# A change to a kernel

A Trainium2 kernel in Tile for eight cores. Each change is traced through the code before it is run; then its result is given, and at the end why.

## The inputs

From the reference program:

~~~python
D_MODEL = 1024
BATCH = 1
SEQ = 512
DEPTH = 2
CHUNK = 64
Q_BLOCK = 128
ROPE_THETA = 10000.0
LN_EPS = 1e-5
RMS_EPS = 1e-6
NEG_INF = -1e30
DEEPNORM_ALPHA = (2.0 * DEPTH) ** 0.25
DEEPNORM_BETA = (8.0 * DEPTH) ** -0.25
MLA_HEADS = 8
MLA_Q_RANK = 384
MLA_KV_RANK = 256
MLA_NOPE = 64
MLA_ROPE = 32
MLA_V = 64
REL_HEADS = 4
REL_DIM = 64
REL_BACK_CHUNKS = 8
MAX_REL_DIST = 256
REL_TABLE = (CHUNK - 1) + MAX_REL_DIST + 1
SWA_Q_HEADS = 4
SWA_KV_HEADS = 2
SWA_GROUP = SWA_Q_HEADS // SWA_KV_HEADS
SWA_DIM = 64
SWA_WINDOW = 128
SWA_BACK_CHUNKS = SWA_WINDOW // CHUNK
MIX_WIDTH = MLA_HEADS * MLA_V + REL_HEADS * REL_DIM + SWA_Q_HEADS * SWA_DIM
IN_SPLITS = [
    MLA_Q_RANK, MLA_KV_RANK, MLA_ROPE,
    REL_HEADS * REL_DIM, REL_HEADS * REL_DIM, REL_HEADS * REL_DIM,
    SWA_Q_HEADS * SWA_DIM, SWA_KV_HEADS * SWA_DIM, SWA_KV_HEADS * SWA_DIM,
]
IN_COLS = int(sum(IN_SPLITS))
IN_SPLIT_POINTS = [int(c) for c in np.cumsum(IN_SPLITS)[:-1]]
PEER_HEADS = 8
def setup_float32(seed: int = 0) -> dict:
    key = jax.random.key(0)
    ks = jax.random.split(key, 17)
    n = lambda k, shape: jax.random.normal(k, shape, dtype=jnp.float32)
    dk = MLA_NOPE + MLA_ROPE
    return {
        'x': n(ks[0], (BATCH, SEQ, D_MODEL)),
        'w_in': n(ks[1], (DEPTH, D_MODEL, IN_COLS)) * D_MODEL ** -0.5,
        'mla_q_norm': 1.0 + 0.01 * n(ks[2], (DEPTH, MLA_Q_RANK)),
        'mla_w_uq': n(ks[3], (DEPTH, MLA_Q_RANK, MLA_HEADS * dk)) * MLA_Q_RANK ** -0.5,
        'mla_kv_norm': 1.0 + 0.01 * n(ks[4], (DEPTH, MLA_KV_RANK)),
        'mla_w_ukv': n(ks[5], (DEPTH, MLA_KV_RANK, MLA_HEADS * (MLA_NOPE + MLA_V))) * MLA_KV_RANK ** -0.5,
        'rel_bias': 0.2 * n(ks[6], (DEPTH, REL_HEADS, REL_TABLE)),
        'swa_sinks': 0.5 * n(ks[7], (DEPTH, SWA_Q_HEADS)),
        'w_out': n(ks[8], (DEPTH, MIX_WIDTH, D_MODEL)) * (MIX_WIDTH ** -0.5 * DEEPNORM_BETA),
        'ln1_g': 1.0 + 0.01 * n(ks[9], (DEPTH, D_MODEL)),
        'ln1_b': 0.01 * n(ks[10], (DEPTH, D_MODEL)),
        'peer_wq': n(ks[11], (DEPTH, D_MODEL, PEER_HEADS * PEER_KEY_DIM)) * D_MODEL ** -0.5,
        'peer_keys': n(ks[12], (DEPTH, PEER_HEADS, 2, N_KEYS, PEER_KEY_DIM // 2)) * (PEER_KEY_DIM // 2) ** -0.5,
        'peer_u': n(ks[13], (DEPTH, N_EXPERTS, D_MODEL)) * D_MODEL ** -0.5,
        'peer_v': n(ks[14], (DEPTH, N_EXPERTS, D_MODEL)) * DEEPNORM_BETA,
        'ln2_g': 1.0 + 0.01 * n(ks[15], (DEPTH, D_MODEL)),
        'ln2_b': 0.01 * n(ks[16], (DEPTH, D_MODEL)),
    }
def setup_float32(seed=0):
    import zlib
    import numpy as np
    out = dict(_drawn_inputs(seed))
    spreads = {}
    factors = {'mla_q_norm': 7.369, 'mla_kv_norm': 6.796, 'swa_sinks': 44.267}
    for name, (base, spread) in spreads.items():
        noise = np.random.default_rng([zlib.crc32(name.encode()), seed]).standard_normal(out[name].shape)
        drawn = base * np.exp(spread * noise) if base else spread * noise
        out[name] = __import__('jax').numpy.asarray(drawn.astype(out[name].dtype))
    for name, factor in factors.items():
        out[name] = (out[name] * factor).astype(out[name].dtype)
    return out
def setup_inputs():
    return {k: jnp.asarray(v).astype(jnp.bfloat16) for k, v in setup_float32(0).items()}
~~~

## The kernel

This version passes the check below. Parts that the changes do not touch are left out, as marked.

~~~python
import ml_dtypes
import numpy as np
import concourse.bass as bass
import concourse.tile as tile
from concourse import mybir
from concourse.kernels.custom_comms.mesh import tile_mesh_alltoall_device, tile_mesh_allgather_device
F32 = mybir.dt.float32
F16 = mybir.dt.float16
BF16 = mybir.dt.bfloat16
I32 = mybir.dt.int32
AF = mybir.ActivationFunctionType
OP = mybir.AluOpType
AX = mybir.AxisListType.X
GROUPS = [list(range(8))]
ALPHA = 4.0 ** 0.25
NEG = -1e30
CORES = ("core_a", "core_b", "hbm")
def input_shard_spec():
    return {
        "x": (None, CORES, None),
        "rel_bias": (None, ("core_a", "core_b"), None),
        "swa_sinks": (None, ("core_a", "core_b")),
        "peer_u": (None, CORES, None),
        "peer_v": (None, CORES, None),
    }
def _tables():
    def rope(dim):
        inv = 10000.0 ** (-np.arange(0, dim, 2, dtype=np.float32) / dim)
        ang = np.arange(512, dtype=np.float32)[:, None] * inv[None, :].astype(np.float32)
        return np.cos(ang).astype(np.float32), np.sin(ang).astype(np.float32)
    c64, s64 = rope(64)
    c32, s32 = rope(32)
    tab = np.zeros((8, 128, 4, 64), np.float32)
# ... lines 34 to 58 left out
    ident = np.eye(128, dtype=np.float32)
    anti = ident[::-1].copy()
    slots = [(a, b) for a in range(16) for b in range(16 // (a + 1))]
    code = np.array([a * 16 + b for a, b in slots], np.int32)
    iconst = np.zeros((128, 128 + 200), np.int32)
    iconst[:, 0:128] = np.arange(128)
    iconst[:, 128:328] = np.tile(code, 4)
# ... lines 66 to 71 left out
def kernel(tc, ins, outs):
# ... lines 73 to 78 left out
    V, S, G, T = nc.vector, nc.scalar, nc.gpsimd, nc.tensor
    with (
        tc.tile_pool(name="sb", bufs=1) as sb,
        tc.tile_pool(name="psum", bufs=8, space=bass.MemoryType.PSUM) as psum,
        tc.tile_pool(name="dram", bufs=1, space=bass.MemoryType.DRAM) as dram,
    ):
        def ps(dtype=F32):
            if dtype == BF16:
                return psum.tile([128, 1024], BF16, tag="ps", name="psb")
            return psum.tile([128, 512], F32, tag="ps", name="psf")
        def sbt(shape, dtype, tag, bufs=None):
            return sb.tile(shape, dtype, tag=tag, name=tag, bufs=bufs)
# ... lines 91 to 102 left out
        ident = identf[:]
# ... lines 104 to 107 left out
        onesm = sbt([128, 128], F32, "onesm")
# ... lines 109 to 111 left out
        CG = ((0, 672), (1312, 1952), (672, 1312))
        def load_win(l, groups):
            if l not in w_in:
                w_in[l] = sbt([128, 8, 1952], BF16, "XU"[l])
            v = ins["w_in"][l].rearrange("(k p) n -> p k n", p=128)
            for c0, c1 in groups:
                for h in range(2):
                    eng = nc.scalar if h == 1 and l == 0 and c0 == 0 else nc.sync
                    eng.dma_start(w_in[l][:, 4 * h:4 * h + 4, c0:c1], v[:, 4 * h:4 * h + 4, c0:c1])
# ... lines 121 to 131 left out
        def put_vecs(tag):
            row, n, cols = vec_rows[tag]
            pv = ps(BF16)
            T.transpose(pv[:, 0:n], row[:], fcb[0:n, 0:n])
            V.tensor_copy(cols[:], pv[:, 0:n])
        load_vecs("vr", nc.scalar, (("mla_q_norm", 3), ("mla_kv_norm", 2)))
        load_win(0, CG[0:1])
        pc = sbt([128, 772], F32, "pc")
        nc.sync.dma_start(pc[:, 0:260], percore_d[bass.ds(pid, 1), :, 0:260].rearrange("o p f -> (o p) f"))
        tab = pc[:, 0:256].rearrange("p (a t) -> p a t", a=4)
        cmask = pc[:, 260:772]
        f_rel = pc[:, 256:257]
        f_swa = pc[:, 257:258]
        sinkadd = pc[:, 258:259]
        def vec(nm, l):
            tag, o, w = vec_off[nm]
            return vec_rows[tag][2][:, o + l * w:o + (l + 1) * w]
        sink_sb = sbt([128, 2], F32, "sink")
        sink_b = sbt([128, 2], BF16, "sinkb")
        hank = {}
        def load_bias(l):
            erow = erows[l]
            V.tensor_copy(erow[0:1, 0:64], erow[0:1, 64:65].to_broadcast([1, 64]))
            V.tensor_copy(erow[0:1, 384:640], erow[0:1, 383:384].to_broadcast([1, 256]))
            ed = dram.tile([1, 640], BF16, tag=f"ed{l}", name=f"ed{l}")
            nc.gpsimd.dma_start(ed[:], erow[:])
# ... lines 158 to 161 left out
            hank[l] = xh
        def bias_tile(l):
            pb = ps(BF16)
            for d in range(4):
                T.transpose(pb[:, (3 - d) * 128:(4 - d) * 128], hank[l][:, d, :], antib)
            b = sbt([128, 512], F32, f"bm{l}")
            V.scalar_tensor_tensor(b[:], pb[:, 0:512], f_rel, cmask, op0=OP.mult, op1=OP.add)
            return b
        def after(dst, src):
            G.tensor_copy(dst, src)
        def load_small(l, gate=None):
            pw = sbt([128, 8192], BF16, "PTG")
            uq = pw[:, 4096:6400].rearrange("p (k n) -> p k n", k=3)
            nc.sync.dma_start(uq, ins["mla_w_uq"][l].rearrange("(k p) n -> p k n", p=128))
            ukv = sbt([128, 2, 1024], BF16, "ukv")
            if l == 1:
                after(ukv[0:1, 0, 0:1], gate)
            nc.sync.dma_start(ukv[:], ins["mla_w_ukv"][l].rearrange("(k p) n -> p k n", p=128))
            small_w[l] = (uq, ukv, pw)
# ... lines 181 to 194 left out
        def perm_c(l):
            wp = small_w[l][2][:, 0:3328].rearrange("p (k n) -> p k n", k=8)
            for hf in range(2):
                for q, eng in ((0, V), (1, V), (2, V), (3, V if l == 0 else G)):
                    s6 = w_in[l][:, 2 * q:2 * q + 2, 1440:1824].rearrange("p k (h two f) -> p k h two f", two=2, f=32)
                    d6 = wp[:, 2 * q:2 * q + 2, 0:384].rearrange("p k (h two f) -> p k h two f", two=2, f=32)
                    eng.tensor_copy(d6[:, :, :, hf, :], s6[:, :, :, 1 - hf, :])
        def load_wout(l, gate):
            wo = sbt([128, 8, 1024], BF16, "Y")
            src = ins["w_out"][l]
            if l == 0:
                after(wo[:, 0:2, 0:1].rearrange("p c o -> p (c o)"), gate[:, 0:2])
            nc.sync.dma_start(wo[0:64, :, :], src[0:512, :].rearrange("(c p) n -> p c n", p=64))
            for t in range(2):
                o = 512 + 256 * t
                nc.sync.dma_start(wo[64:128, t::2, :], src[o:o + 256, :].rearrange("(c p) n -> p c n", p=64))
            return wo
        def load_wq(l, gate):
            wq = sbt([128, 8, 1024], BF16, "Y2")
            after(wq[0:1, 0, 0:1], gate)
            nc.sync.dma_start(wq[:], ins["peer_wq"][l].rearrange("(k p) n -> p k n", p=128))
            return wq
        def load_keys(l, gate):
            kr = sbt([128, 8, 128], BF16, "keyraw")
            after(kr[0:1, 0, 0:65:64], gate[:, 0:2])
            for p in range(2):
                nc.sync.dma_start(kr[:, :, p * 64:(p + 1) * 64], ins["peer_keys"][l, :, p, :, :].rearrange("h n d -> n h d"))
            kt = sbt([128, 8, 128], BF16, "keyT")
            pk = ps(BF16)
            for h in range(8):
                T.transpose(pk[:, h * 128:(h + 1) * 128], kr[:, h, :], identb)
            S.copy(kt[:].rearrange("p h n -> p (h n)"), pk[:])
            return kt
        uTs = {}
        big_raw = {}
        def uT_big(l, e0):
            t = sbt([128, 8, 1024], BF16, "Y2")
            for e in range(8):
                big_raw[l, e0 + e] = t[:, e, :]
            for q in range(2):
                if q == 1 and l == 0:
                    return lambda gate: (after(t[0:1, 4, 0:1], gate), nc.sync.dma_start(t[:, 4:8, :], ins["peer_u"][0, 512:1024, :].rearrange("(e p) n -> p e n", p=128)))
                r = (e0 + 4 * q) * 128
                nc.sync.dma_start(t[:, 4 * q:4 * q + 4, :], ins["peer_u"][l, r:r + 512, :].rearrange("(e p) n -> p e n", p=128))
        def uT_chunks(l, ets, engs, gate=None):
            if l > 1:
                return
            if l not in uTs:
                uTs[l] = sbt([128, 8, 2048], BF16, "UX"[l])
            for n, et in enumerate(ets):
                if (l, et) in big_raw:
                    ur = big_raw[l, et]
                else:
                    urt = sbt([128, 1024], BF16, "uraw", bufs=4)
                    if gate is not None:
                        after(urt[0:1, 0:1], gate)
                    nc.sync.dma_start(urt[:], ins["peer_u"][l, et * 128:(et + 1) * 128, :])
                    ur = urt[:]
                pu = ps(BF16)
                for dt in range(8):
                    T.transpose(pu[:, dt * 128:(dt + 1) * 128], ur[:, dt * 128:(dt + 1) * 128], identb)
                dst = uTs[l][:, :, et * 128:(et + 1) * 128]
                src = pu[:].rearrange("p (a b) -> p a b", a=8)
                if engs[n % len(engs)] == "v":
                    V.tensor_copy(dst, src)
                else:
                    S.copy(dst, src)
        def load_v(l, gate):
            vt = sbt([128, 16, 1024], BF16, "XU"[l])
            after(vt[0:1, 0:16:4, 0:1].rearrange("p c o -> p (c o)"), gate)
# ... lines 265 to 267 left out
        def rstd(y, v, tag, n):
            V.tensor_scalar(y[:].bitcast(I32), v[:].bitcast(I32), -0.5, float(0x5F1FFFF9), op0=OP.mult, op1=OP.add)
            t = sbt([128, n], F32, tag)
            c = -0.703952253
            for m in (2.38924456, 3.0 / c ** 2):
                V.tensor_tensor(t[:], y[:], y[:], op=OP.mult)
                V.tensor_tensor(t[:], t[:], v[:], op=OP.mult)
                V.scalar_tensor_tensor(y[:], t[:], -m, y[:], op0=OP.add, op1=OP.mult)
            return -0.5 * c ** 3
        def residual_norm(pieces, g, b):
            z = sbt([128, 8, 64], F32, "z")
            sq = sbt([128, 8, 64], F32, "t0")
            pm = ps()
            n = len(pieces)
            sts = []
            def stat(i):
                T.matmul(pm[:, 0:128], onesm[:], sts[i][:].rearrange("p a t -> p (a t)"), start=i == 0, stop=i == n - 1, skip_group_check=True)
            for i, (a0, a1, write) in enumerate(pieces):
                zi = z[:, a0:a1, :]
                write(zi)
                if i:
                    stat(i - 1)
                st = sbt([128, 2, 64], F32, "lnst", bufs=2)
                sts.append(st)
                S.activation(sq[:, a0:a1, :], zi, AF.Square)
                V.tensor_reduce(st[:, 0, :], zi.rearrange("p a t -> p t a"), axis=AX, op=OP.add)
                V.tensor_reduce(st[:, 1, :], sq[:, a0:a1, :].rearrange("p a t -> p t a"), axis=AX, op=OP.add)
            stat(n - 1)
            mean = sbt([128, 64], F32, "lnmean")
            V.tensor_scalar(mean[:], pm[:, 0:64], 1.0 / 1024, None, op0=OP.mult)
            m2 = sbt([128, 64], F32, "lnm2")
            V.tensor_tensor(m2[:], mean[:], mean[:], op=OP.mult)
            V.scalar_tensor_tensor(m2[:], pm[:, 64:128], 1.0 / 1024, m2[:], op0=OP.mult, op1=OP.subtract)
            r = sbt([128, 64], F32, "lnr")
            V.tensor_scalar(m2[:], m2[:], 1e-5, None, op0=OP.add)
            c = rstd(r, m2, "lnt", 64)
            for eng, a0, a1 in ((G, 5, 8), (V, 0, 5)):
                za = z[:, a0:a1, :]
                eng.tensor_tensor(za, za, mean[:].unsqueeze(1).to_broadcast([128, a1 - a0, 64]), op=OP.subtract)
                eng.tensor_tensor(za, za, g[:, a0:a1].unsqueeze(2).to_broadcast([128, a1 - a0, 64]), op=OP.mult)
            V.scalar_tensor_tensor(z[:], z[:], c, r[:].unsqueeze(1).to_broadcast([128, 8, 64]), op0=OP.mult, op1=OP.mult)
            return z
        def norm_out(z, b, x, X2):
            bb = b.unsqueeze(2).to_broadcast([128, 8, 64])
            V.tensor_tensor(X2[:, 0], z[:], bb, op=OP.add)
            V.tensor_tensor(x[:], z[:], bb, op=OP.add)
            V.tensor_tensor(X2[:, 1], x[:], X2[:, 0], op=OP.subtract)
# ... lines 315 to 329 left out
        big_rest = uT_big(0, 0)
        def warm(n, rhs):
            pw = ps()
            w = rhs.free_size()
            for _ in range(n):
                T.matmul(pw[:, 0:w], identh[:] if rhs.dtype == F16 else identb, rhs, start=True, stop=True)
        load_vecs("vl", nc.gpsimd, (("ln1_g", 8), ("ln1_b", 8), ("ln2_g", 8), ("ln2_b", 8)))
        warm(16, fcb[:, 0:384])
        Vs = sbt([128, 2, 4, 64], F32, "Vs")
# ... lines 339 to 343 left out
        for l in range(2):
            nhl = 1 if l == 0 else 2
            def xrhs(j, k):
                return xb[:, k, :] if l == 0 else X2[:, j, k, :]
# ... lines 348 to 356 left out
            ]
            def inproj(bk):
                plan = plans[bk]
                nj = nhl if bk == 0 else 1
                full = [p for p in plan if p[2] == 128]
                narrow = [p for p in plan if p[2] < 128]
                for part in (full, narrow):
                    for j in range(nj):
                        for k in range(8):
                            for i, (sl, base, m, which, c0) in enumerate(part):
                                lw = (w if which == "w" else wp)[:, k, c0:c0 + m]
                                T.matmul(pbv[bk][base:base + m, sl, :], lw, xrhs(j, k), start=k + i + j == 0 and part is full,
                                         stop=k == 7 and i == len(part) - 1 and j == nj - 1, skip_group_check=True)
            wp = perm_a(l)
            inproj(0)
            uqp = perm_q(l)
            if l == 0:
                put_vecs("vr")
            else:
                perm_c(l)
                inproj(2)
                uT_chunks(1, range(10, 12), "a")
            A = sbt([128, 8, 4, 64], F32, "Z1")
            G.memset(A[96:128, :, 0:2, :], 0.0)
            lg = sbt([128, 5, 64], F32, "hsq")
            sqt = sbt([128, 5, 64], F32, "sqt")
            S.activation(sqt[:], pbv[0][:, 0:5, :], AF.Square)
            V.tensor_tensor(lg[:, 0:3, :], pbv[0][:, 0:3, :], vec("mla_q_norm", l).unsqueeze(2).to_broadcast([128, 3, 64]), op=OP.mult)
            V.tensor_tensor(lg[:, 3:5, :], pbv[0][:, 3:5, :], vec("mla_kv_norm", l).unsqueeze(2).to_broadcast([128, 2, 64]), op=OP.mult)
            L2 = sbt([128, 2, 5, 64], F16, "lat2")
            S.copy(L2[:, 0], lg[:])
            V.tensor_tensor(L2[:, 1], lg[:], L2[:, 0], op=OP.subtract)
            krs = sbt([128, 2, 64], F32, "krs")
            V.tensor_tensor(krs[64:96], pbv[0][64:96, 5:7, :], tab[64:96, 2:4, :], op=OP.mult)
            pn = ps()
            for j in range(3):
                T.matmul(pn[:, 0:64], onesm[:], sqt[:, j, :], start=j == 0, stop=j == 2)
            for j in range(2):
                T.matmul(pn[:, 64:128], onesm[:], sqt[:, 3 + j, :], start=j == 0, stop=j == 1)
            ms = sbt([128, 2, 64], F32, "rms")
            V.tensor_scalar(ms[:, 0, :], pn[:, 0:64], 96.0 / 384, 96e-6, op0=OP.mult, op1=OP.add)
            V.tensor_scalar(ms[:, 1, :], pn[:, 64:128], 1.0 / 256, 1e-6, op0=OP.mult, op1=OP.add)
            rr = sbt([128, 2, 64], F32, "rr")
            c = rstd(rr[:].rearrange("p a t -> p (a t)"), ms[:].rearrange("p a t -> p (a t)"), "rmst", 128)
            V.tensor_scalar(rr[:], rr[:], c, None, op0=OP.mult)
            rq, rkv = rr[:, 0, :], rr[:, 1, :]
            pkv, pq, pqp = ps(), ps(), ps()
            pkv, pq, pqp = [p[:].rearrange("p (h t) -> p h t", h=8) for p in (pkv, pq, pqp)]
            if l == 1:
                inproj(1)
            for h in range(8):
                for j in range(2):
                    for k in range(3):
                        T.matmul(pqp[64:96, h, :], uqp[:, k, h, :], L2[:, j, k, :], start=k + j == 0, stop=k + j == 3)
            for h in range(8):
                for j in range(2):
                    for k in range(3):
                        T.matmul(pq[0:96, h, :], uq[:, k, h * 96:(h + 1) * 96], L2[:, j, k, :], start=k + j == 0, stop=k + j == 3)
            for h in range(8):
                for j in range(2):
                    for k in range(2):
                        T.matmul(pkv[:, h, :], ukv[:, k, h * 128:(h + 1) * 128], L2[:, j, 3 + k, :], start=k + j == 0, stop=k + j == 2)
            if l == 0:
                perm_c(0)
                inproj(2)
                inproj(1)
            else:
                uT_chunks(1, range(12, 14), "a")
            bc8 = lambda ap: ap.unsqueeze(1).to_broadcast([ap.shape[0], 8, 64])
            sw = sbt([128, 6, 64], F32, "sw")
            c2 = lambda a, n: tab[:, a, :].unsqueeze(1).to_broadcast([128, n, 64])
            V.tensor_tensor(sw[:, 0:2, :], pbv[2][:, 0:2, :], c2(0, 2), op=OP.mult)
            V.tensor_tensor(sw[:, 2:4, :], pbv[2][:, 2:4, :], c2(1, 2), op=OP.mult)
            V.tensor_tensor(sw[:, 4, :], pbv[2][:, 5, :], tab[:, 0, :], op=OP.mult)
            V.tensor_tensor(sw[:, 5, :], pbv[2][:, 4, :], tab[:, 1, :], op=OP.mult)
            for rh in range(2):
                rows = slice(64 * rh, 64 * rh + 64)
                G.tensor_tensor(A[0:64, 2 * rh + 1::4, 2, :], sw[rows, 0:2, :], sw[rows, 2:4, :], op=OP.add)
                V.tensor_tensor(A[0:64, 4 * rh + 1:4 * rh + 4:2, 3, :], sw[rows, 4:5, :].to_broadcast([64, 2, 64]), sw[rows, 5:6, :].to_broadcast([64, 2, 64]), op=OP.add)
            G.tensor_tensor(A[64:96, :, 1, :], bc8(krs[64:96, 0, :]), bc8(krs[64:96, 1, :]), op=OP.add)
            for rh in range(2):
                rows = slice(64 * rh, 64 * rh + 64)
                d0 = 2 * rh
                S.copy(A[64:128, 4 * rh + 1:4 * rh + 4:2, 3, :], pbv[2][rows, 6:7, :].to_broadcast([64, 2, 64]))
                S.copy(A[0:64, d0::4, 2, :], pbv[1][rows, 0:2, :])
                S.copy(A[0:64, d0::4, 3, :], pbv[1][rows, 2:4, :])
                S.copy(A[64:128, d0::4, 3, :], pbv[1][rows, 4:6, :])
            cq = sbt([128, 2, 64], F32, "cq")
            V.tensor_tensor(cq[64:96], tab[64:96, 2:4, :], rq[64:96, :].unsqueeze(1).to_broadcast([32, 2, 64]), op=OP.mult)
            tq = sbt([128, 8, 64], F32, "t0")
            tqp = sbt([128, 8, 64], F32, "t1")
            V.tensor_tensor(tqp[64:96], pqp[64:96], bc8(cq[64:96, 1, :]), op=OP.mult)
            V.tensor_tensor(A[0:64, :, 0, :], pq[0:64], bc8(rq[0:64]), op=OP.mult)
            V.tensor_tensor(tq[64:96], pq[64:96], bc8(cq[64:96, 0, :]), op=OP.mult)
            G.tensor_tensor(A[64:96, :, 0, :], tq[64:96], tqp[64:96], op=OP.add)
            V.tensor_tensor(A[0:64, :, 1, :], pkv[0:64], bc8(rkv[0:64]), op=OP.mult)
            V.tensor_tensor(A[64:128, :, 2, :], pkv[64:128], bc8(rkv[64:128]), op=OP.mult)
            R = sbt([128, 4, 8, 64], F32, "Z2")
            tile_mesh_alltoall_device(tc, R[:], A[:], "R p S s t -> S p s R t", replica_groups=GROUPS)
            Rf = R[:].rearrange("p s r t -> p s (r t)")
            if l == 0:
                G.tensor_scalar(sink_sb[:], sink_b[:], f_swa, sinkadd, op0=OP.mult, op1=OP.add)
            bmt = bias_tile(0) if l == 0 else bm1
            uT_chunks(l, range(0, 4) if l == 0 else range(14, 16), "av")
            if l == 0:
                big_rest(R[0:1, 0, 0, 0:1])
            wo = load_wout(l, R[:, 0, 0, :])
            if l == 1:
                wq = load_wq(1, R[0:1, 0, 0, 0:1])
            uT = uTs[l]
            warm(7 if l == 0 else 12, L2[:].rearrange("p a k t -> p (a k t)")[:, 0:512])
            PTt = sbt([128, 2, 4, 512], F32, "PTG")
            order = [(qt, s) for qt in (3, 2, 1, 0) for s in (1, 0)]
            sps = {}
            def qk(qt, s):
                Lk = 128 * (qt + 1)
                dk = 96 if s == 0 else 64
                qs, ks = (0, 1) if s == 0 else (2, 3)
                p1 = ps()
                tc.keep_in_program_order(T.matmul(p1[:, 0:Lk], Rf[0:dk, qs, qt * 128:(qt + 1) * 128], Rf[0:dk, ks, 0:Lk], start=True, stop=s == 1))
                if s == 0:
                    T.matmul(p1[:, Lk - 64:Lk], mrow[0:1, 0:128], mrow[0:1, 128:192], start=False, stop=True)
                sps[qt, s] = p1
            pin = tc.keep_in_program_order
            Yb = sbt([128, 8, 2, 64], F16, "Yb")
            Pn, nms, pts, pys = {}, {}, {}, {}
            def v_heads(s):
                pt = ps()
                for kt in range(4):
                    pin(T.transpose(pt[:, kt * 128:(kt + 1) * 128], Rf[:, 2 + s, kt * 128:(kt + 1) * 128], ident))
                pin(S.copy(Vs[:, s], pt[:].rearrange("p (k n) -> p k n", k=4)[:, :, 64:128]))
            def soft_max(it):
                qt, s = it
                Lk = 128 * (qt + 1)
                p1 = sps[it]
                P = Pn[it] = sbt([128, 512], F32, "P", bufs=4)
                nm = nms[it] = sbt([128, 4], F32, "nm", bufs=8)
                if s == 0:
                    src = p1
                    pin(V.tensor_reduce(nm[:, 0:1], p1[:, 0:Lk], axis=AX, op=OP.max, negate=True))
                else:
                    src = P
                    pin(V.scalar_tensor_tensor(P[:, 0:Lk], p1[:, 0:Lk], 0.125, bmt[:, 512 - Lk:512], op0=OP.mult, op1=OP.add))
                    pin(V.tensor_reduce(nm[:, 0:1], P[:, 0:Lk], axis=AX, op=OP.max))
                    pin(V.tensor_scalar(nm[:, 0:1], nm[:, 0:1], sink_sb[:, l:l + 1], -1.0, op0=OP.max, op1=OP.mult))
                if s == 1:
                    pin(S.activation(nm[:, 2:3], sink_sb[:, l:l + 1], AF.Exp, bias=nm[:, 0:1]))
                pin(S.activation(P[:, 0:Lk], src[:, 0:Lk], AF.Exp, bias=nm[:, 0:1], accum_out=nm[:, 1:2]))
            def normalise(it):
                qt, s = it
                Lk = 128 * (qt + 1)
                P, nm = Pn[it], nms[it]
                if s == 1:
                    pin(V.tensor_tensor(nm[:, 1:2], nm[:, 1:2], nm[:, 2:3], op=OP.add))
                pin(V.reciprocal(nm[:, 3:4], nm[:, 1:2]))
                pin(G.tensor_scalar(P[:, 0:Lk], P[:, 0:Lk], nm[:, 3:4], 1.0, op0=OP.mult, op1=OP.mult))
            def turn(it):
                qt, s = it
                pt = ps()
                for kt in range(qt + 1):
                    pin(T.transpose(pt[:, kt * 128:(kt + 1) * 128], Pn[it][:, kt * 128:(kt + 1) * 128], ident))
                pts[it] = pt
            def unload(it):
                qt, s = it
                dst = PTt[:, s, 0:qt + 1, qt * 128:(qt + 1) * 128]
                srcp = pts[it][:, 0:128 * (qt + 1)].rearrange("p (k n) -> p k n", n=128)
                pin(V.tensor_copy(dst, srcp) if s == 0 else S.copy(dst, srcp))
            def pv(it):
                qt, s = it
                if qt % 2:
                    pys[s] = ps()
                qc = slice(qt * 128, (qt + 1) * 128)
                for kt in range(qt + 1):
                    pin(T.matmul(pys[s][0:64, qc], Vs[:, s, kt, :], PTt[:, s, kt, qc], start=kt == 0, stop=kt == qt))
            def emit_y(it):
                qt, s = it
                if qt % 2 == 0:
                    rows = slice(64 * s, 64 * s + 64)
                    cs = slice(qt * 128, qt * 128 + 256)
                    rs = slice(2 * qt, 2 * qt + 4)
                    pyv = pys[s][0:64, cs].rearrange("p (r t) -> p r t", t=64)
                    pin(S.copy(Yb[rows, rs, 0, :], pyv))
                    pin(V.tensor_tensor(Yb[rows, rs, 1, :], pyv, Yb[rows, rs, 0, :], op=OP.subtract))
            qk(*order[0])
            for s in range(2):
                v_heads(s)
            for it in order[1:4]:
                qk(*it)
            for i in range(len(order) + 4):
                at = lambda d: order[i - d] if 0 <= i - d < len(order) else None
                if at(0):
                    soft_max(at(0))
                if at(1):
                    normalise(at(1))
                if at(2):
                    turn(at(2))
                if i >= 1 and i + 3 < len(order):
                    qk(*order[i + 3])
                if at(3):
                    unload(at(3))
                if at(3):
                    pv(at(3))
                if at(4):
                    emit_y(at(4))
                if l == 0 and i in (3, 5):
                    uT_chunks(0, [4 + i // 4], "a")
            keyT = load_keys(l, R[0:1, 0, 0, :])
            if l == 0:
                bm1 = bias_tile(1)
                put_vecs("vl")
            Yr = sbt([128, 8, 128], F16, "Yr")
            tile_mesh_alltoall_device(tc, Yr[:], Yb[:].rearrange("p r a t -> p r (a t)"), replica_groups=GROUPS)
            uT_chunks(l, range(6, 8) if l == 0 else [], "av")
            if l == 0:
                wq = load_wq(0, Yb[0:1, 0, 0, 0:1])
            warm(5, Yb[:].rearrange("p r a t -> p (r a t)")[:, 0:512])
            def mix_piece(a0, a1):
                def write(zi):
                    pm = ps()
                    for dt in range(a0, a1):
                        for c in range(8):
                            for j in range(2):
                                T.matmul(pm[:, (dt - a0) * 64:(dt - a0) * 64 + 64], wo[:, c, dt * 128:(dt + 1) * 128], Yr[:, c, j * 64:j * 64 + 64], start=c + j == 0, stop=c + j == 8)
                    V.scalar_tensor_tensor(zi, xT[:, a0:a1, :], ALPHA, pm[:, 0:(a1 - a0) * 64].rearrange("p (a t) -> p a t", t=64), op0=OP.mult, op1=OP.add)
                return (a0, a1, write)
            z = residual_norm([mix_piece(0, 5), mix_piece(5, 8)], vec("ln1_g", l), vec("ln1_b", l))
            x1 = sbt([128, 8, 64], F32, "x1")
            X2 = sbt([128, 2, 8, 64], F16, "X2")
            norm_out(z, vec("ln1_b", l), x1, X2)
            XA = sbt([128, 8, 8, 64], F16, "Z2")
            tile_mesh_allgather_device(tc, XA[:].rearrange("p r k t -> p r (k t)"), X2[:, 0].rearrange("p k t -> p (k t)"), "R p f -> S p R f", replica_groups=GROUPS)
            uT_chunks(l, range(8, 16) if l == 0 else [], "a", R[0:1, 0, 0, 0:1])
            if l == 1:
                warm(18, Yr[:].rearrange("p r f -> p (r f)")[:, 0:512])
            pqh = ps()
            for j in range(2):
                for h in range(8):
                    for k in range(8):
                        T.matmul(pqh[:, h * 64:h * 64 + 64], wq[:, k, h * 128:(h + 1) * 128], X2[:, j, k, :], start=j + h + k == 0, stop=j == 1 and h == 7 and k == 7, skip_group_check=True)
            vt = load_v(l, XA[0:1, 0, 0, 0:4])
            Q2 = sbt([128, 2, 8, 64], F16, "Q2")
            qv = pqh[:].rearrange("p (h t) -> p h t", h=8)
            S.copy(Q2[:, 0], qv)
            V.tensor_tensor(Q2[:, 1], qv, Q2[:, 0], op=OP.subtract)
            act = sbt([128, 16, 512], F16, "Y2")
            hid = {}
            def gemm1_part(et, part):
# ... lines 604 to 610 left out
            def gemm1(ets):
                for et in ets:
                    gemm1_part(et, 0)
                    gemm1_part(et, 1)
# ... lines 615 to 683 left out
            for tb in range(8):
# ... lines 685 to 704 left out
                if tb % 4 == 3:
                    tile_mesh_alltoall_device(tc, Gr[:, hf].rearrange("p r e t -> p r (e t)"), Gm[:, hf, :].rearrange("p (r f) -> p r f", r=8), replica_groups=GROUPS)
            gemm1(range(12, 16))
            for e0, e1 in ((0, 12), (12, 16)):
                for hf in range(2):
                    for et in range(e0, e1):
                        V.tensor_tensor(a5[:, et, hf], a5[:, et, hf], Gr[:, hf, :, et, :], op=OP.mult)
            if l == 0:
                w_in[1] = sbt([128, 8, 1952], BF16, "U")
                after(w_in[1][0:1, 0:8:4, 40:1952:640], Gr[0:1, 1, 0:2, 0, 0:3])
                load_win(1, CG)
                load_small(1, Gr[0:1, 1, 0, 0, 0:1])
            PIECES = ((0, 4), (4, 7), (7, 8))
            Ps = sbt([128, 4096], F16, "Z1")
            Pr = sbt([128, 4096], F16, "Z2")
            pf = None
            def evac(dt, bank, a0, a1):
                dst = Ps[:, a0 * 512:a1 * 512].rearrange("p (r k t) -> p r k t", r=8, t=64)[:, :, dt - a0, :]
                src = bank[:].rearrange("p (r t) -> p r t", r=8)
                if dt % 2 == 0:
                    S.copy(dst, src)
                else:
                    V.tensor_copy(dst, src)
            def send(a0, a1):
                o = slice(a0 * 512, a1 * 512)
                tile_mesh_alltoall_device(tc, Pr[:, o].rearrange("p (r f) -> p r f", r=8), Ps[:, o].rearrange("p (r f) -> p r f", r=8), replica_groups=GROUPS)
            def ffn_piece(a0, a1):
                def write(zi):
                    pf = ps()
                    w64 = (a1 - a0) * 64
                    for r in range(8):
                        T.matmul(pf[:, 0:w64], identh[:], Pr[:, a0 * 512 + r * w64:a0 * 512 + (r + 1) * w64], start=r == 0, stop=r == 7)
                    V.scalar_tensor_tensor(zi, x1[:, a0:a1, :], ALPHA, pf[:, 0:w64].rearrange("p (a t) -> p a t", t=64), op0=OP.mult, op1=OP.add)
                return (a0, a1, write)
# ... lines 739 to 745 left out
            for a0, a1 in PIECES[1:]:
                for dt in range(a0, a1):
                    pd = ps()
                    for et in range(16):
                        T.matmul(pd[:], vt[:, et, dt * 128:(dt + 1) * 128], act[:, et, :], start=et == 0, stop=et == 15)
                    evac(dt, pd, a0, a1)
                send(a0, a1)
            uT_chunks(l + 1, range(0, 4), "av")
            if l == 0:
                uT_big(1, 4)
            last = PIECES[-1][0] * 512
            z = residual_norm([ffn_piece(*p) for p in PIECES], vec("ln2_g", l), vec("ln2_b", l))
            uT_chunks(l + 1, range(4, 10), "a")
            warm(4 if l == 0 else 16, Pr[:, last:last + 512])
            if l == 0:
                xT = sbt([128, 8, 64], F32, "xT")
                X2 = sbt([128, 2, 8, 64], F16, "X2")
                norm_out(z, vec("ln2_b", l), xT, X2)
        xo = sbt([128, 8, 64], BF16, "xb")
        orow = sbt([64, 1024], BF16, "rows")
        oa = sbt([64, 2, 8, 512], BF16, "PTG")
        oall = [oa[:, hf] for hf in range(2)]
        ov = out[0].rearrange("(r t) d -> t r d", r=8)
        for hf in range(2):
            ds = slice(4 * hf, 4 * hf + 4)
            V.tensor_tensor(xo[:, ds, :], z[:, ds, :], vec("ln2_b", 1)[:, ds].unsqueeze(2).to_broadcast([128, 4, 64]), op=OP.add)
            po = ps(BF16)
            for j in range(4):
                T.transpose(po[0:64, j * 128:(j + 1) * 128], xo[:, 4 * hf + j, :], identb)
# ... lines 775 to 779 left out
~~~

## The check

Each version is built for the chip and then run in the instruction-level simulator with its race detector on. The run must end, and the outputs must be finite and agree with the reference within bounds. A version can fail by a data race, a semaphore race, a deadlock, NaN or inf, wrong values, a read of memory that it has not written, or a refusal by the build. The simulator fills memory that was never written with NaN and refuses most reads of bytes that still belong to an earlier tile. Tile gives a tile its slot at its first write; tiles of one tag take their slots in the order in which the code first writes them, while other ready work may be reordered; a deadlock over slots is found when the kernel is built.

## Change 1, to the kernel above

~~~diff
--- before.py
+++ after.py
@@ -146,6 +146,7 @@
         def vec(nm, l):
             tag, o, w = vec_off[nm]
             return vec_rows[tag][2][:, o + l * w:o + (l + 1) * w]
+        sinkadd_e = sbt([128, 1], F32, "sinke")
         sink_sb = sbt([128, 2], F32, "sink")
         sink_b = sbt([128, 2], BF16, "sinkb")
         hank = {}
@@ -228,14 +229,19 @@
         uTs = {}
         big_raw = {}
         def uT_big(l, e0):
-            t = sbt([128, 8, 1024], BF16, "Y2")
+            t = sbt([128, 8, 1024], BF16, "Y2" if l == 0 else "Y")
             for e in range(8):
                 big_raw[l, e0 + e] = t[:, e, :]
-            for q in range(2):
-                if q == 1 and l == 0:
-                    return lambda gate: (after(t[0:1, 4, 0:1], gate), nc.sync.dma_start(t[:, 4:8, :], ins["peer_u"][0, 512:1024, :].rearrange("(e p) n -> p e n", p=128)))
-                r = (e0 + 4 * q) * 128
-                nc.sync.dma_start(t[:, 4 * q:4 * q + 4, :], ins["peer_u"][l, r:r + 512, :].rearrange("(e p) n -> p e n", p=128))
+            def load(q0, q1):
+                nc.sync.dma_start(t[:, q0:q1, :], ins["peer_u"][l, (e0 + q0) * 128:(e0 + q1) * 128, :].rearrange("(e p) n -> p e n", p=128))
+            if l == 0:
+                load(0, 2)
+                def rest(gate):
+                    after(t[0:1, 2, 0:1], gate)
+                    load(2, 8)
+                return rest
+            load(0, 4)
+            load(4, 8)
         def uT_chunks(l, ets, engs, gate=None):
             if l > 1:
                 return
@@ -375,9 +381,12 @@
             else:
                 perm_c(l)
                 inproj(2)
-                uT_chunks(1, range(10, 12), "a")
-            A = sbt([128, 8, 4, 64], F32, "Z1")
-            G.memset(A[96:128, :, 0:2, :], 0.0)
+            A = sbt([128, 2, 8, 2, 64], F32, "Z1")
+            G.memset(A[64:128, 1, :, 1, :], 0.0)
+            R = sbt([128, 2, 2, 8, 64], F32, "Z2")
+            Rf = [R[:, g].rearrange("p s r t -> p s (r t)") for g in range(2)]
+            def exchange(g):
+                tile_mesh_alltoall_device(tc, R[:, g], A[:, g], "R p S s t -> S p s R t", replica_groups=GROUPS)
             lg = sbt([128, 5, 64], F32, "hsq")
             sqt = sbt([128, 5, 64], F32, "sqt")
             S.activation(sqt[:], pbv[0][:, 0:5, :], AF.Square)
@@ -389,10 +398,10 @@
             krs = sbt([128, 2, 64], F32, "krs")
             V.tensor_tensor(krs[64:96], pbv[0][64:96, 5:7, :], tab[64:96, 2:4, :], op=OP.mult)
             pn = ps()
-            for j in range(3):
-                T.matmul(pn[:, 0:64], onesm[:], sqt[:, j, :], start=j == 0, stop=j == 2)
-            for j in range(2):
-                T.matmul(pn[:, 64:128], onesm[:], sqt[:, 3 + j, :], start=j == 0, stop=j == 1)
+            sqs = sbt([128, 2, 64], F32, "rmsq")
+            V.tensor_reduce(sqs[:, 0, :], sqt[:, 0:3, :].rearrange("p a t -> p t a"), axis=AX, op=OP.add)
+            V.tensor_tensor(sqs[:, 1, :], sqt[:, 3, :], sqt[:, 4, :], op=OP.add)
+            T.matmul(pn[:, 0:128], onesm[:], sqs[:].rearrange("p a t -> p (a t)"), start=True, stop=True)
             ms = sbt([128, 2, 64], F32, "rms")
             V.tensor_scalar(ms[:, 0, :], pn[:, 0:64], 96.0 / 384, 96e-6, op0=OP.mult, op1=OP.add)
             V.tensor_scalar(ms[:, 1, :], pn[:, 64:128], 1.0 / 256, 1e-6, op0=OP.mult, op1=OP.add)
@@ -400,91 +409,105 @@
             c = rstd(rr[:].rearrange("p a t -> p (a t)"), ms[:].rearrange("p a t -> p (a t)"), "rmst", 128)
             V.tensor_scalar(rr[:], rr[:], c, None, op0=OP.mult)
             rq, rkv = rr[:, 0, :], rr[:, 1, :]
-            pkv, pq, pqp = ps(), ps(), ps()
-            pkv, pq, pqp = [p[:].rearrange("p (h t) -> p h t", h=8) for p in (pkv, pq, pqp)]
-            if l == 1:
-                inproj(1)
-            for h in range(8):
-                for j in range(2):
-                    for k in range(3):
-                        T.matmul(pqp[64:96, h, :], uqp[:, k, h, :], L2[:, j, k, :], start=k + j == 0, stop=k + j == 3)
-            for h in range(8):
-                for j in range(2):
-                    for k in range(3):
-                        T.matmul(pq[0:96, h, :], uq[:, k, h * 96:(h + 1) * 96], L2[:, j, k, :], start=k + j == 0, stop=k + j == 3)
-            for h in range(8):
-                for j in range(2):
-                    for k in range(2):
-                        T.matmul(pkv[:, h, :], ukv[:, k, h * 128:(h + 1) * 128], L2[:, j, 3 + k, :], start=k + j == 0, stop=k + j == 2)
-            if l == 0:
+            bc8 = lambda ap, n=8: ap.unsqueeze(1).to_broadcast([ap.shape[0], n, 64])
+            def latent_heads():
+                cq = sbt([128, 2, 64], F32, "cq")
+                V.tensor_tensor(cq[64:96], tab[64:96, 2:4, :], rq[64:96, :].unsqueeze(1).to_broadcast([32, 2, 64]), op=OP.mult)
+                pq, pqp = [ps()[:].rearrange("p (h t) -> p h t", h=8) for _ in range(2)]
+                pkv = [ps()[:, 0:256].rearrange("p (h t) -> p h t", h=4) for _ in range(2)]
+                for h in range(8):
+                    for j in range(2):
+                        for k in range(3):
+                            T.matmul(pqp[64:96, h, :], uqp[:, k, h, :], L2[:, j, k, :], start=k + j == 0, stop=k + j == 3)
+                for h in range(8):
+                    for j in range(2):
+                        for k in range(3):
+                            T.matmul(pq[0:96, h, :], uq[:, k, h * 96:(h + 1) * 96], L2[:, j, k, :], start=k + j == 0, stop=k + j == 3)
+                for h in range(8):
+                    for j in range(2):
+                        for k in range(2):
+                            T.matmul(pkv[h // 4][:, h % 4, :], ukv[:, k, h * 128:(h + 1) * 128], L2[:, j, 3 + k, :], start=k + j == 0, stop=k + j == 2)
+                tq = sbt([128, 8, 64], F32, "t0")
+                tqp = sbt([128, 8, 64], F32, "t1")
+                V.tensor_tensor(tqp[64:96], pqp[64:96], bc8(cq[64:96, 1, :]), op=OP.mult)
+                V.tensor_tensor(tq[64:96], pq[64:96], bc8(cq[64:96, 0, :]), op=OP.mult)
+                G.tensor_tensor(A[64:96, 0, :, 0, :], tq[64:96], tqp[64:96], op=OP.add)
+                V.tensor_tensor(A[0:64, 0, :, 0, :], pq[0:64], bc8(rq[0:64]), op=OP.mult)
+                for hf in range(2):
+                    hs = slice(4 * hf, 4 * hf + 4)
+                    V.tensor_tensor(A[0:64, 0, hs, 1, :], pkv[hf][0:64], bc8(rkv[0:64], 4), op=OP.mult)
+                    for sl in range(2):
+                        r0 = 64 + 32 * sl
+                        V.tensor_tensor(A[96:128, 0, hs, sl, :], pkv[hf][r0:r0 + 32], bc8(rkv[r0:r0 + 32], 4), op=OP.mult)
+                exchange(0)
+            def banded_heads():
+                sw = sbt([128, 6, 64], F32, "sw")
+                c2 = lambda a, n: tab[:, a, :].unsqueeze(1).to_broadcast([128, n, 64])
+                V.tensor_tensor(sw[:, 0:2, :], pbv[2][:, 0:2, :], c2(0, 2), op=OP.mult)
+                V.tensor_tensor(sw[:, 2:4, :], pbv[2][:, 2:4, :], c2(1, 2), op=OP.mult)
+                V.tensor_tensor(sw[:, 4, :], pbv[2][:, 5, :], tab[:, 0, :], op=OP.mult)
+                V.tensor_tensor(sw[:, 5, :], pbv[2][:, 4, :], tab[:, 1, :], op=OP.mult)
+                for rh in range(2):
+                    rows = slice(64 * rh, 64 * rh + 64)
+                    G.tensor_tensor(A[0:64, 1, 2 * rh + 1::4, 0, :], sw[rows, 0:2, :], sw[rows, 2:4, :], op=OP.add)
+                    V.tensor_tensor(A[0:64, 1, 4 * rh + 1:4 * rh + 4:2, 1, :], sw[rows, 4:5, :].to_broadcast([64, 2, 64]), sw[rows, 5:6, :].to_broadcast([64, 2, 64]), op=OP.add)
+                for rh in range(2):
+                    rows = slice(64 * rh, 64 * rh + 64)
+                    d0 = 2 * rh
+                    S.copy(A[64:128, 1, 4 * rh + 1:4 * rh + 4:2, 0, :], pbv[2][rows, 6:7, :].to_broadcast([64, 2, 64]))
+                    S.copy(A[0:64, 1, d0::4, 0, :], pbv[1][rows, 0:2, :])
+                    S.copy(A[0:64, 1, d0::4, 1, :], pbv[1][rows, 2:4, :])
+                    S.copy(A[64:128, 1, d0::4, 0, :], pbv[1][rows, 4:6, :])
+                exchange(1)
+            G.tensor_tensor(A[64:96, 0, :, 1, :], bc8(krs[64:96, 0, :]), bc8(krs[64:96, 1, :]), op=OP.add)
+            if l == 0:
+                latent_heads()
                 perm_c(0)
                 inproj(2)
                 inproj(1)
+                banded_heads()
             else:
-                uT_chunks(1, range(12, 14), "a")
-            bc8 = lambda ap: ap.unsqueeze(1).to_broadcast([ap.shape[0], 8, 64])
-            sw = sbt([128, 6, 64], F32, "sw")
-            c2 = lambda a, n: tab[:, a, :].unsqueeze(1).to_broadcast([128, n, 64])
-            V.tensor_tensor(sw[:, 0:2, :], pbv[2][:, 0:2, :], c2(0, 2), op=OP.mult)
-            V.tensor_tensor(sw[:, 2:4, :], pbv[2][:, 2:4, :], c2(1, 2), op=OP.mult)
-            V.tensor_tensor(sw[:, 4, :], pbv[2][:, 5, :], tab[:, 0, :], op=OP.mult)
-            V.tensor_tensor(sw[:, 5, :], pbv[2][:, 4, :], tab[:, 1, :], op=OP.mult)
-            for rh in range(2):
-                rows = slice(64 * rh, 64 * rh + 64)
-                G.tensor_tensor(A[0:64, 2 * rh + 1::4, 2, :], sw[rows, 0:2, :], sw[rows, 2:4, :], op=OP.add)
-                V.tensor_tensor(A[0:64, 4 * rh + 1:4 * rh + 4:2, 3, :], sw[rows, 4:5, :].to_broadcast([64, 2, 64]), sw[rows, 5:6, :].to_broadcast([64, 2, 64]), op=OP.add)
-            G.tensor_tensor(A[64:96, :, 1, :], bc8(krs[64:96, 0, :]), bc8(krs[64:96, 1, :]), op=OP.add)
-            for rh in range(2):
-                rows = slice(64 * rh, 64 * rh + 64)
-                d0 = 2 * rh
-                S.copy(A[64:128, 4 * rh + 1:4 * rh + 4:2, 3, :], pbv[2][rows, 6:7, :].to_broadcast([64, 2, 64]))
-                S.copy(A[0:64, d0::4, 2, :], pbv[1][rows, 0:2, :])
-                S.copy(A[0:64, d0::4, 3, :], pbv[1][rows, 2:4, :])
-                S.copy(A[64:128, d0::4, 3, :], pbv[1][rows, 4:6, :])
-            cq = sbt([128, 2, 64], F32, "cq")
-            V.tensor_tensor(cq[64:96], tab[64:96, 2:4, :], rq[64:96, :].unsqueeze(1).to_broadcast([32, 2, 64]), op=OP.mult)
-            tq = sbt([128, 8, 64], F32, "t0")
-            tqp = sbt([128, 8, 64], F32, "t1")
-            V.tensor_tensor(tqp[64:96], pqp[64:96], bc8(cq[64:96, 1, :]), op=OP.mult)
-            V.tensor_tensor(A[0:64, :, 0, :], pq[0:64], bc8(rq[0:64]), op=OP.mult)
-            V.tensor_tensor(tq[64:96], pq[64:96], bc8(cq[64:96, 0, :]), op=OP.mult)
-            G.tensor_tensor(A[64:96, :, 0, :], tq[64:96], tqp[64:96], op=OP.add)
-            V.tensor_tensor(A[0:64, :, 1, :], pkv[0:64], bc8(rkv[0:64]), op=OP.mult)
-            V.tensor_tensor(A[64:128, :, 2, :], pkv[64:128], bc8(rkv[64:128]), op=OP.mult)
-            R = sbt([128, 4, 8, 64], F32, "Z2")
-            tile_mesh_alltoall_device(tc, R[:], A[:], "R p S s t -> S p s R t", replica_groups=GROUPS)
-            Rf = R[:].rearrange("p s r t -> p s (r t)")
+                inproj(1)
+                banded_heads()
+                latent_heads()
+            last = R[0:1, 1 - l, 0, 0, 0:4]
+            tc.keep_in_program_order(S.activation(sinkadd_e[:], sinkadd, AF.Exp))
             if l == 0:
                 G.tensor_scalar(sink_sb[:], sink_b[:], f_swa, sinkadd, op0=OP.mult, op1=OP.add)
-            bmt = bias_tile(0) if l == 0 else bm1
-            uT_chunks(l, range(0, 4) if l == 0 else range(14, 16), "av")
-            if l == 0:
-                big_rest(R[0:1, 0, 0, 0:1])
-            wo = load_wout(l, R[:, 0, 0, :])
+            if l == 0:
+                uT_chunks(0, range(2), "av")
+                big_rest(last[:, 0:1])
+            wo = load_wout(l, R[:, 1 - l, 0, 0, 0:4])
             if l == 1:
-                wq = load_wq(1, R[0:1, 0, 0, 0:1])
+                wq = load_wq(1, last[:, 0:1])
             uT = uTs[l]
-            warm(7 if l == 0 else 12, L2[:].rearrange("p a k t -> p (a k t)")[:, 0:512])
+            if l == 0:
+                warm(7, L2[:].rearrange("p a k t -> p (a k t)")[:, 0:512])
             PTt = sbt([128, 2, 4, 512], F32, "PTG")
-            order = [(qt, s) for qt in (3, 2, 1, 0) for s in (1, 0)]
+            order = [(qt, s) for s in (l, 1 - l) for qt in (3, 2, 1, 0)]
             sps = {}
             def qk(qt, s):
                 Lk = 128 * (qt + 1)
                 dk = 96 if s == 0 else 64
-                qs, ks = (0, 1) if s == 0 else (2, 3)
                 p1 = ps()
-                tc.keep_in_program_order(T.matmul(p1[:, 0:Lk], Rf[0:dk, qs, qt * 128:(qt + 1) * 128], Rf[0:dk, ks, 0:Lk], start=True, stop=s == 1))
+                tc.keep_in_program_order(T.matmul(p1[:, 0:Lk], Rf[s][0:dk, 0, qt * 128:(qt + 1) * 128], Rf[s][0:dk, 1, 0:Lk], start=True, stop=s == 1))
                 if s == 0:
                     T.matmul(p1[:, Lk - 64:Lk], mrow[0:1, 0:128], mrow[0:1, 128:192], start=False, stop=True)
                 sps[qt, s] = p1
+            bmt = None if l == 0 else bm1
             pin = tc.keep_in_program_order
             Yb = sbt([128, 8, 2, 64], F16, "Yb")
-            Pn, nms, pts, pys = {}, {}, {}, {}
+            Pn, nms, pts, pys, vts = {}, {}, {}, {}, {}
             def v_heads(s):
                 pt = ps()
+                vts[s] = pt[:, 0:256].rearrange("p (k n) -> p k n", k=4)
                 for kt in range(4):
-                    pin(T.transpose(pt[:, kt * 128:(kt + 1) * 128], Rf[:, 2 + s, kt * 128:(kt + 1) * 128], ident))
-                pin(S.copy(Vs[:, s], pt[:].rearrange("p (k n) -> p k n", k=4)[:, :, 64:128]))
+                    cs = slice(kt * 128, (kt + 1) * 128)
+                    if s == 0:
+                        for sl in range(2):
+                            pin(T.transpose(vts[s][:, kt, 32 * sl:32 * sl + 32], Rf[0][96:128, sl, cs], ident[96:128, 96:128]))
+                    else:
+                        pin(T.transpose(vts[s][:, kt, :], Rf[1][64:128, 0, cs], ident[64:128, 64:128]))
             def soft_max(it):
                 qt, s = it
                 Lk = 128 * (qt + 1)
@@ -524,49 +547,52 @@
             def pv(it):
                 qt, s = it
                 if qt % 2:
-                    pys[s] = ps()
+                    pys[s, qt // 2] = ps()
                 qc = slice(qt * 128, (qt + 1) * 128)
                 for kt in range(qt + 1):
-                    pin(T.matmul(pys[s][0:64, qc], Vs[:, s, kt, :], PTt[:, s, kt, qc], start=kt == 0, stop=kt == qt))
+                    pin(T.matmul(pys[s, qt // 2][0:64, qc], Vs[:, s, kt, :], PTt[:, s, kt, qc], start=kt == 0, stop=kt == qt))
             def emit_y(it):
                 qt, s = it
                 if qt % 2 == 0:
                     rows = slice(64 * s, 64 * s + 64)
                     cs = slice(qt * 128, qt * 128 + 256)
                     rs = slice(2 * qt, 2 * qt + 4)
-                    pyv = pys[s][0:64, cs].rearrange("p (r t) -> p r t", t=64)
+                    pyv = pys[s, qt // 2][0:64, cs].rearrange("p (r t) -> p r t", t=64)
                     pin(S.copy(Yb[rows, rs, 0, :], pyv))
                     pin(V.tensor_tensor(Yb[rows, rs, 1, :], pyv, Yb[rows, rs, 0, :], op=OP.subtract))
-            qk(*order[0])
-            for s in range(2):
-                v_heads(s)
-            for it in order[1:4]:
+            for it in order[:2]:
                 qk(*it)
+            v_heads(l)
             for i in range(len(order) + 4):
                 at = lambda d: order[i - d] if 0 <= i - d < len(order) else None
+                if i == 2 and l == 0:
+                    bmt = bias_tile(0)
                 if at(0):
                     soft_max(at(0))
+                if i in (1, 4):
+                    sv = l if i == 1 else 1 - l
+                    pin(S.copy(Vs[:, sv], vts[sv]))
                 if at(1):
                     normalise(at(1))
                 if at(2):
                     turn(at(2))
-                if i >= 1 and i + 3 < len(order):
-                    qk(*order[i + 3])
+                if i + 2 < len(order):
+                    qk(*order[i + 2])
+                if i == 3:
+                    v_heads(1 - l)
                 if at(3):
                     unload(at(3))
                 if at(3):
                     pv(at(3))
                 if at(4):
                     emit_y(at(4))
-                if l == 0 and i in (3, 5):
-                    uT_chunks(0, [4 + i // 4], "a")
-            keyT = load_keys(l, R[0:1, 0, 0, :])
+            keyT = load_keys(l, last)
             if l == 0:
                 bm1 = bias_tile(1)
                 put_vecs("vl")
             Yr = sbt([128, 8, 128], F16, "Yr")
             tile_mesh_alltoall_device(tc, Yr[:], Yb[:].rearrange("p r a t -> p r (a t)"), replica_groups=GROUPS)
-            uT_chunks(l, range(6, 8) if l == 0 else [], "av")
+            uT_chunks(l, range(2, 8) if l == 0 else range(12, 16), "av")
             if l == 0:
                 wq = load_wq(0, Yb[0:1, 0, 0, 0:1])
             warm(5, Yb[:].rearrange("p r a t -> p (r a t)")[:, 0:512])
@@ -585,7 +611,7 @@
             norm_out(z, vec("ln1_b", l), x1, X2)
             XA = sbt([128, 8, 8, 64], F16, "Z2")
             tile_mesh_allgather_device(tc, XA[:].rearrange("p r k t -> p r (k t)"), X2[:, 0].rearrange("p k t -> p (k t)"), "R p f -> S p R f", replica_groups=GROUPS)
-            uT_chunks(l, range(8, 16) if l == 0 else [], "a", R[0:1, 0, 0, 0:1])
+            uT_chunks(l, range(8, 16) if l == 0 else [], "a", R[0:1, 1, 0, 0, 0:1])
             if l == 1:
                 warm(18, Yr[:].rearrange("p r f -> p (r f)")[:, 0:512])
             pqh = ps()
@@ -714,6 +740,7 @@
                 after(w_in[1][0:1, 0:8:4, 40:1952:640], Gr[0:1, 1, 0:2, 0, 0:3])
                 load_win(1, CG)
                 load_small(1, Gr[0:1, 1, 0, 0, 0:1])
+                uT_big(1, 4)
             PIECES = ((0, 4), (4, 7), (7, 8))
             Ps = sbt([128, 4096], F16, "Z1")
             Pr = sbt([128, 4096], F16, "Z2")
@@ -751,11 +778,9 @@
                     evac(dt, pd, a0, a1)
                 send(a0, a1)
             uT_chunks(l + 1, range(0, 4), "av")
-            if l == 0:
-                uT_big(1, 4)
             last = PIECES[-1][0] * 512
             z = residual_norm([ffn_piece(*p) for p in PIECES], vec("ln2_g", l), vec("ln2_b", l))
-            uT_chunks(l + 1, range(4, 10), "a")
+            uT_chunks(l + 1, range(4, 12), "a")
             warm(4 if l == 0 else 16, Pr[:, last:last + 512])
             if l == 0:
                 xT = sbt([128, 8, 64], F32, "xT")
~~~

### Trace

1. The hunks, in order.
 - New `sinkadd_e`, [128,1] F32, tag "sinke".
 - `uT_big`: tag "Y" for l=1; l=0 loads rows 0:2, then 2:8 behind a gate.
 - `A` becomes [128,2,8,2,64] (Z1), `R` [128,2,2,8,64] (Z2), with one all-to-all per group.
 - The rms sums are reduced on VectorE into `sqs` (tag "rmsq"), then one matmul into `pn`.
 - `latent_heads` and `banded_heads` replace the straight code; `pkv` takes two banks.
 - Exp on `sinkadd`; new gates `last`; new `order`; `bias_tile(0)` at i=2.
 - `v_heads` transposes partial partitions into `vts`; the `Vs` copies move to i=1 and i=4; `pys` is keyed by (s, qt//2).
 - The uT chunks are redistributed and `uT_big(1, 4)` moves earlier.

2. Is every byte of `A` written before an exchange sends it? Group 0, slot 0: rows 0:64 from `pq`, 64:96 from `tq`+`tqp`, 96:128 from `pkv[hf][64:96]`. Slot 1: rows 0:64 from `pkv`, 64:96 from `krs`, 96:128 from `pkv[hf][96:128]`. Both hf cover heads 0:4 and 4:8. The `krs` add stands before the `if l == 0`, ahead of `exchange(0)` in both layers. Group 0 is complete.

3. Group 1, slot 0, rows 0:64: `2 * rh + 1::4` gives heads 1,5 and 3,7; `d0::4` gives 0,4 and 2,6. Rows 64:128: `4 * rh + 1:4 * rh + 4:2` gives 1,3 and 5,7 from `pbv[2]`, and `d0::4` the even heads from `pbv[1]`. Slot 1, rows 0:64: heads 1,3,5,7 by VectorE, even ones by ScalarE; rows 64:128 by `G.memset(A[64:128, 1, :, 1, :], 0.0)`. No NaN hole remains.

4. Exchange shapes: `A[:, g]` is (p, S=8, s=2, t=64) and `R[:, g]` is (p, s=2, R=8, t=64), which fits "R p S s t -> S p s R t". The two calls write disjoint halves of `R` and are emitted in the same order on all cores within a layer.

5. Are the shifted products legal? `A[96:128, 0, hs, sl, :]` from `pkv[hf][64:96]` times `rkv[64:96]`: one PSUM and one SBUF input, so the two-SBUF-input quadrant hazard of the Trainium skill's VectorE page does not arise. Shapes are [32,4,64] on all three. In filling `A`, GpSimd touches only `tq`, `tqp`, `sw`, `krs` and `A`, all in SBUF.

6. Rms: `sqs[:, 0]` sums three slices over the innermost axis and `sqs[:, 1]` adds slices 3 and 4; the matmul on [128,128] puts the q sum in columns 0:64 and the kv sum in 64:128. That is the same arithmetic as the removed accumulations, and `ms` reads the same columns.

7. `v_heads(0)`: input [32,128] from rows 96:128, identity `ident[96:128, 96:128]` on the same partitions, output [128,32]. The Trainium skill's TensorE page lists row starts 0/32/64/96. Slot 0 holds V dims 0:32 and slot 1 holds 32:64, landing at columns 0:32 and 32:64. `v_heads(1)` takes 64 rows from 64:128 of slot 0, where banded V now sits. All eight transposes into the first bank use the same row tile, so two row tiles do not meet in that bank.

8. `Vs` timing, l=0: `v_heads(0)` precedes the loop, the copy is at i=1, and the first `pv` is at i=3. `v_heads(1)` is at i=3, the copy at i=4, and the first s=1 `pv` (order[4]) at i=7. For l=1 the roles of s swap and the same distances hold.

9. Can the PSUM tag (8 slots) lock? Trip i=0: two scores, `vts`, and a third score make four. Trip i=3, l=0, at worst: scores 4 and 5, `pt0`, `pt1`, `vts[1]`, `pys`, and perhaps `pb` and score 3. That is eight; score 3 is freed by `soft_max` issued earlier, `pb` by its VectorE read at i=2, and `pt0` by `unload` before `pv`. Trip i=7: scores are exhausted; transposes 4 and 5, `pys[0, 0]` and `pys[1, 1]`. The key split is needed because `pys[0, 0]` is emitted at i=7, and it is drained. No slot waits on a later instruction.

10. `pys[s, 1]` takes qt=3 at columns 384:512 and qt=2 at 256:384; `emit_y` at qt=2 reads 256:512. qt=2's start flag clears bits, not data, by the PSUM page, and qt=3 is already finished. Values hold.

11. `bmt` at l=0: None until i=2, first used by `soft_max` of (3,1) at i=4. At l=1, `bm1` exists from layer 0 and is used at i=0. `sink_sb` is written before the loop of l=0.

12. Tag "Y": `wo(0)`, then `Gr` of layer 0 (last read by the gate of `load_small(1, ...)`, just above the moved call), then `uT_big(1, 4)`, then `wo(1)`, then `Gr` of layer 1. `wo(0)` is last read in `mix_piece`, ahead of the moved call. Tile 1 is last read by chunks 4..11 at the end of layer 0, before `load_wout(1)`. Tag "Y2": `uT_big(0)`, `wq(0)`, `act`, `wq(1)`, `act`. Chunks 2..7 read the first before `load_wq(0, ...)` is emitted. No cycle follows.

13. Chunk coverage. l=0: 0,1; 2..7; 8..15. l=1: 0..3, 4..11, 12..15. Sixteen each. `big_raw` for l=0 covers 0..7, with `load(2, 8)` emitted before chunk 2; for l=1 it covers 4..11, and rows 512:1536 match e0=4.

14. Gates: `last` is [1,4], and `gate[:, 0:2]` fits `kr[0:1, 0, 0:65:64]`. `R[:, 1, 0, 0, 0:4]` gives [128,2] for `wo`. Does the gate on `R` for chunks 8..15, read after `XA` (same Z2 tag) is named, close a ring? `XA`'s write waits for `R`'s accessors; those copies need only `uraw` slots, freed by transposes and ScalarE copies that never need `XA`. It does not.

15. `sinkadd_e` reads column 258, inside the loaded 0:260, and nobody reads the result. Its contents come from `_tables`, partly left out; no infinite exp follows from the printed lines. Added space is 516 bytes before padding, in two small tags; `A`, `R` and "Y" keep their sizes.

16. PTG: `PTt` first writes at `unload`, after `uq` and `wp` have had their last reads in `latent_heads` and `inproj`, in both layer orders.

17. Forecast: no fault was followed to an end. The riskiest new access is the partial transpose at partition 96, closed by `ident[96:128, 96:128]` on the same rows with the V halves written by `A[96:128, 0, hs, sl, :]`. Remaining doubt lies in builder rules for that form and in slot order. A pass is expected.

Verdict before the run: it passes the check (chance of passing: 79 in 100).

### Result

The version passed the check.

## Why change 1 passed

A near version read memory that it had not written, or went out of bounds:

~~~text
concourse.bass_interp.WorkerFailure: Worker process crashed during simulation: 1 (exit code 1), 2 (exit code 1), 3 (exit code 1), 4 (exit code 1), 5 (exit code 1), 6 (exit code 1), 7 (exit code 1), 8 (exit code 1)
Worker 1 raised RuntimeError: Attempt to read data for psum tensor psf_734 (id: 31) accessed memory that's potentially conflicting with
- psf_625 (line 88, id: 15)
- psf_683 (line 88, id: 23)
~~~

From that version to this one:

~~~diff
--- before.py
+++ after.py
@@ -548,8 +548,8 @@
                 qt, s = it
                 if qt % 2:
-                    pys[s] = ps()
+                    pys[s, qt // 2] = ps()
                 qc = slice(qt * 128, (qt + 1) * 128)
                 for kt in range(qt + 1):
-                    pin(T.matmul(pys[s][0:64, qc], Vs[:, s, kt, :], PTt[:, s, kt, qc], start=kt == 0, stop=kt == qt))
+                    pin(T.matmul(pys[s, qt // 2][0:64, qc], Vs[:, s, kt, :], PTt[:, s, kt, qc], start=kt == 0, stop=kt == qt))
             def emit_y(it):
                 qt, s = it
@@ -558,5 +558,5 @@
                     cs = slice(qt * 128, qt * 128 + 256)
                     rs = slice(2 * qt, 2 * qt + 4)
-                    pyv = pys[s][0:64, cs].rearrange("p (r t) -> p r t", t=64)
+                    pyv = pys[s, qt // 2][0:64, cs].rearrange("p (r t) -> p r t", t=64)
                     pin(S.copy(Yb[rows, rs, 0, :], pyv))
                     pin(V.tensor_tensor(Yb[rows, rs, 1, :], pyv, Yb[rows, rs, 0, :], op=OP.subtract))
~~~

The change makes `order` run all four query tiles of one `s` before the other. The easiest place to break is the name under which `pv` and `emit_y` share a PSUM tile.

In trip i, `pv(at(3))` precedes `emit_y(at(4))`. For the first `s`, qt=3, 2 and 1 are `order[0]` to `order[2]`, so at i=5 `pv` of qt=1 runs before `emit_y` of qt=2. `pys[s, qt // 2] = ps()` puts the new tile under key 0, so `emit_y` at qt=2 still finds key 1, whose columns 256:512 were written at i=3 and i=4.

The near version's `pys[s] = ps()` rebinds the name at i=5. `emit_y` then reads columns 256:512 of the new tile, where only 128:256 had been written at that point. The rest of that bank still belongs to earlier tiles, which fits the refusal naming `psf_734` against `psf_625` and `psf_683`; that `psf_734` is this tile is likely, since the message does not tie the name to a line.

The older kernel kept the single key safely because its order alternated `s`: `emit_y` of (2,1) fell at i=6 and `pv` of (1,1) at i=7. The rule comes from the code's order and from the message.

On a chip. No chip run of this version is shown, and a pass in the simulator leaves that open.

The trace in hindsight. The forecast was right. Step 10 decided it: key 1 holds qt=3 and qt=2, and `emit_y` at qt=2 reads 256:512. It did not set `pv` of qt=1 against that read at i=5.

Step 9 is false in "The key split is needed because `pys[0, 0]` is emitted at i=7". At i=7 the new tile has s=1, which a key of `s` alone already separates; the clash is at i=5, within one `s`. Step 9 is also false in "Trip i=7: scores are exhausted": no new score is issued, but `soft_max(at(0))` still reads the score of `order[7]`, issued at i=5.

The pass settles the doubts of step 17 over builder rules and slot order. Step 15 leaned on left-out lines of `_tables`.

To carry over. When a loop order changes in a software pipeline, write out per trip which stage rebinds a dictionary entry and which later stage still reads it. Where the producer of the next tile is called before the consumer of the last, check that the key tells the two tiles apart.
